# A change to a kernel

A Trainium2 kernel in raw Bass. Each change is traced through the code before it is run; then its result is given, and at the end why.

## The inputs

From the reference program:

~~~python
D_MODEL = 1024
BATCH = 1
SEQ = 256
DEPTH = 2
PLE_DIM = 256
N_MIXERS = 2
D_FF = 2816
FFN_HALF = 0.5
MLA_HEADS = 16
MLA_Q_RANK = 512
MLA_KV_RANK = 256
MLA_NOPE = 64
MLA_ROPE = 32
MLA_V = 64
ROPE_THETA = 10000.0
FOX_HEADS = 16
FOX_HEAD_DIM = 64
Q_BLOCK = 128
EPS = 1e-6
N_MLA_LAYERS = (DEPTH + N_MIXERS - 1) // N_MIXERS
N_FOX_LAYERS = DEPTH // N_MIXERS
DEPTH_2 = 1
BRANCH_W = D_MODEL // 2
POOL_WINDOWS = (2, 4, 8, 16)
N_POOL_GROUPS = len(POOL_WINDOWS)
POOL_GROUP_W = BRANCH_W // N_POOL_GROUPS
DILATED_GROUPS = ((128, 1), (512, 4), (2048, 16))
N_ATT_GROUPS = len(DILATED_GROUPS)
HEAD_DIM = 64
HEADS_PER_GROUP = BRANCH_W // HEAD_DIM
N_ATT_HEADS = N_ATT_GROUPS * HEADS_PER_GROUP
QKV_W = N_ATT_HEADS * HEAD_DIM
NUM_BUCKETS = 32
MAX_DISTANCE = 1024
IN_W = 2 * BRANCH_W + 3 * QKV_W + BRANCH_W + 2 * D_MODEL
RMS_EPS = 1e-6
NEG_INF = -1e30
_drawn_inputs = setup_inputs
def setup_inputs(seed=0):
    out = dict(first_inputs(seed))
    for name, value in second_inputs(seed + 1).items():
        if name != "x":
            out[name + "_2"] = value
    return out
def setup_inputs(seed=0):
    import zlib
    import numpy as np
    out = dict(_drawn_inputs(seed))
    spreads = {}
    factors = {'mla_g_q_lat': 3.292,
     'mla_g_qn': 3.404,
     'mla_g_kn': 3.43,
     'fox_g_qn': 3.068,
     'fox_g_kn': 2.706,
     'norm_gain_2': 3.971,
     'b_gate_2': 28.701,
     'rel_bias_2': 4.641,
     'pool_scale_2': 3.137}
    for name, (base, spread) in spreads.items():
        noise = np.random.default_rng([zlib.crc32(name.encode()), seed]).standard_normal(out[name].shape)
        drawn = base * np.exp(spread * noise) if base else spread * noise
        out[name] = __import__('jax').numpy.asarray(drawn.astype(out[name].dtype))
    for name, factor in factors.items():
        out[name] = (out[name] * factor).astype(out[name].dtype)
    return out
~~~

## The kernel

This version passes the check below. Parts that the changes do not touch are left out, as marked.

~~~python
from contextlib import ExitStack
import numpy as np
import concourse.bass as bass
from concourse import mybir
F32 = mybir.dt.float32
F32R = mybir.dt.float32r
BF16 = mybir.dt.bfloat16
I32 = mybir.dt.int32
ALU = mybir.AluOpType
ACT = mybir.ActivationFunctionType
AX = mybir.AxisListType.X
P = 128
# ... lines 13 to 19 left out
H = 16
QR, KVR, ROPE, NOPE = 512, 256, 32, 64
DQ = NOPE + ROPE
# ... lines 23 to 27 left out
RING = 4
GC = 2048
# ... lines 30 to 49 left out
def plan():
    sizes = {
# ... lines 52 to 55 left out
        "mla": (14, 12 + H, (H // 2 + 2, H // 2 + 2, H + 2, H + 1), (H + 2, H + 2, H + 2, H + 1)),
# ... lines 57 to 61 left out
    order = [("n0", "norm"), ("f0", "ffn_t"), ("n1", "norm"), ("mla", "mla"), ("n2", "norm"),
             ("f1", "ffn_p"), ("n3", "norm"), ("p0", "ple"), ("n4", "norm"), ("f2", "ffn"), ("n5", "norm"),
             ("fox", "fox"), ("n6", "norm"), ("f3", "ffn_p"), ("n7", "norm"), ("p1", "ple"), ("n8", "norm"),
             ("b2", "b2")]
    g = q = 0
    f, r = [0] * 4, [0] * 4
    at = {}
    for name, kind in order:
        at[name] = (g, q, tuple(f), tuple(r))
        dg, dq, df, dr = sizes[kind]
        g, q = g + dg, q + dq
        f = [a + b for a, b in zip(f, df)]
# ... lines 74 to 79 stand in the diff
HEADS = heads_at()
TABLE_AT = (2, 4, 6)
S_FILL = 10
OT_READS = tuple(HEADS["mla"][1][b] + H for b in range(4))
OT_FILLS = tuple(HEADS["mla"][0][b] + (H // 2, H // 2, H, H)[b] for b in range(4))
SHARE_FILLS = (2, 2, 1, 1)
B2_END = tuple(HEADS["b2"][1][b] + U_FILLS[b] + SHARE_FILLS[b] for b in range(4))
PAIRS = H // 2
MLA_KV, MLA_Q = (4, 7), (5, 6, 8, 9)
# ... lines 89 to 98 left out
def build(nc, I, out):
    with ExitStack() as ctx:
        def sem(name):
            return ctx.enter_context(nc.semaphore(name))
# ... lines 103 to 109 left out
        raw = sb("raw", [P, RING, GC])
        wh = sb("wh", [P, RING, GC], F32R)
        wl = sb("wl", [P, RING, GC], F32R)
# ... lines 113 to 141 left out
        fl = sb("fl", [P, 3, NT, H])
# ... lines 143 to 259 left out
        raw_in = [sem(f"raw_in{i}") for i in range(RING)]
# ... lines 261 to 264 left out
        hi_done = sem("hi_done")
        lo_done = sem("lo_done")
# ... lines 267 to 274 left out
        rstd_done = sem("rstd_done")
        xh_done = sem("xh_done")
        silu_done = sem("silu_done")
        ah_done = sem("ah_done")
        gate_done = sem("gate_done")
        lat_sq = sem("lat_sq")
        lat_rstd = sem("lat_rstd")
        lh_done = sem("lh_done")
        kv_ready = sem("kv_ready")
        h_half = sem("h_half")
# ... lines 285 to 290 stand in the diff
        heads_ss = sem("heads_ss")
        heads_rstd = sem("heads_rstd")
        heads_ready = sem("heads_ready")
        q_rotated = sem("q_rotated")
        max_done = sem("max_done")
        exp_done = sem("exp_done")
        rin_done = sem("rin_done")
        forget_exp = sem("forget_exp")
        forget_in = sem("forget_in")
        decay_out = sem("decay_out")
# ... lines 301 to 331 left out
        def columns(g):
            gm, gx = PLAN["mla"][0], PLAN["fox"][0]
# ... lines 334 to 337 left out
            return DK * H if g == gx + 2 else GC
# ... lines 339 to 341 left out
        def copy_kv(eng, fill, t, n):
# ... lines 343 to 345 left out
            for dst, part in ((dk, src[:, :, 0:NOPE]), (dv, src[:, :, NOPE:])):
                if eng is nc.scalar:
                    c = nc.scalar.activation(dst, part, ACT.Copy, scale=lrs[:, 1, t:t + 1])
# ... lines 349 to 352 left out
        def _(sp):
            def room(g, i=0):
                if g >= RING + 2:
                    sp.wait_ge(lo_done, g - RING - 1 + RING * i)
                elif g >= RING:
                    sp.wait_ge(piece_lo, 4 * (g - RING + 1))
            def fetch(g, parts, i=0):
                room(g, i)
                for dst, src in parts:
                    sp.dma_start(dst, src).then_inc(raw_in[g % RING], 16)
            def tall(g, w, row, col, n=512):
                dst = raw[:, g % RING, 0:4 * n].rearrange("p (k n) -> p k n", k=4)
                src = w[row:row + 512, col:col + n].rearrange("(k p) n -> p k n", p=P)
                fetch(g, [(dst[:, 2 * j:2 * j + 2, :], src[:, 2 * j:2 * j + 2, :]) for j in range(2)])
            def wide(g, w, row, col=0):
                dst = raw[:, g % RING, :].rearrange("p (k n) -> p k n", k=2)
                src = w[row:row + 256, col:col + D].rearrange("(k p) n -> p k n", p=P)
                fetch(g, [(dst[:, j:j + 1, :], src[:, j:j + 1, :]) for j in range(2)])
            def gate_up(g, w, k, c, i=0):
                dst = raw[:, g % RING, :].rearrange("p (k u n) -> p k u n", k=4, u=2)
                fetch(g, [(dst[:, :, j, :], w[512 * k:512 * k + 512, bass.ds(c * 256 + j * FF, 256)]
                           .rearrange("(k p) n -> p k n", p=P)) for j in range(2)], i)
            def ffn(name, w_in, w_out):
                g0 = PLAN[name][0]
                peel = 3 if g0 == 0 else 1
                for c in range(peel):
                    for k in range(2):
# ... lines 380 to 382 left out
                        for j in range(4 * k, 4 * k + 4):
                            sp.dma_start(raw[:, k, 512 * (j % 4):512 * (j % 4) + 512].rearrange("p (u n) -> p u n", u=2),
# ... lines 385 to 398 left out
            g = PLAN["mla"][0]
# ... lines 400 to 418 left out
            for n, c in enumerate(FOX_CHUNKS):
                for k in range(2):
                    tall(g + fox_group(n) + k, I["fox_w_in"][0], 512 * k, 512 * c)
                if n == 0:
                    dst = raw[:, (g + 2) % RING, 0:DK * H].rearrange("p (k n) -> p k n", k=DK)
# ... lines 424 to 442 left out
        def rows_ready(eng, r, t):
            if r == 0:
                eng.wait_ge(x_in[t], 16)
            elif r in (4, 8):
                eng.wait_ge(h_added, NT * (r // 4 - 1) + t + 1)
            else:
                q = {1: PLAN["f0"][1] + 12, 2: PLAN["mla"][1] + 11 + H, 3: PLAN["f1"][1] + 12,
# ... lines 450 to 469 left out
        OH = {"mla": 0, "fox": 4, "b2": 4 + PAIRS}
        @block.tensor
        def _(pe):
# ... lines 473 to 476 left out
            def wait_group(g, i=0):
                pe.wait_ge(lo_done, g - 1 + RING * i)
# ... lines 479 to 491 left out
            def tall_group(g, q, ah_, al_, k0, kts, n, first, last, x_wait=None):
                s = g % RING
                for k in range(kts):
# ... lines 495 to 497 left out
                    for t in range(NT):
                        mm = products(acc(q, t)[:, 0:n], ah_[:, k0 + k, t * P:(t + 1) * P],
                                      al_[:, k0 + k, t * P:(t + 1) * P],
                                      wh[:, s, k * n:(k + 1) * n], wl[:, s, k * n:(k + 1) * n],
# ... lines 502 to 661 left out
            def heads(ready):
# ... lines 663 to 701 left out
                def step(i):
# ... lines 703 to 710 left out
                def begin():
# ... lines 712 to 730 left out
            def turn_o(t, k):
                b, o = 2 * t + k % 2, (k // 2) * P
                pe.wait_ge(m_read[3], HEADS["mla"][1][3] + 2 * k + 2)
# ... lines 734 to 740 left out
            def o_high(k, first):
                wait_group(PLAN["mla"][0] + 10 + k // 2)
                pe.wait_ge(oh_done, OH["mla"] + k % 2 + 1)
# ... lines 744 to 816 left out
            begin, step = heads(mla_ready)
# ... lines 818 to 1188 left out
        def _(act):
            act.dma_start(ident[:, :], I["c_mats"][0]).then_inc(ident_in, 16)
            act.dma_start(gains[:, :], I["gains"]).then_inc(gains_in, 16)
            done = [2]
            def raw_at(g):
                return 32 * (g // RING + (g % RING >= 2))
            def piece(k):
                w = slice(512 * (k % 4), 512 * (k % 4) + 512)
                act.wait_ge(piece_in[k], 16)
                act.activation(wh[:, k // 4, w], raw[:, k // 4, w], ACT.Copy).then_inc(piece_hi, 1)
            def split(g, i=0):
                s, n = g % RING, columns(g)
                act.wait_ge(raw_in[s], raw_at(g) + 32 * i)
                if g >= RING:
                    act.wait_ge(w_used, g - RING + 1 + RING * i)
                act.activation(wh[:, s, 0:n], raw[:, s, 0:n], ACT.Copy).then_inc(hi_done, 1)
            def split_half(n):
                g = done[0]
                s, w = g % RING, slice(n * GC // 2, (n + 1) * GC // 2)
                act.wait_ge(raw_in[s], raw_at(g))
                act.wait_ge(w_used, g - RING + 1)
                e = act.activation(wh[:, s, w], raw[:, s, w], ACT.Copy)
                if n:
                    e.then_inc(hi_done, 1)
                    done[0] += 1
            def split_to(n):
                for g in range(done[0], min(n, NGROUPS)):
                    split(g)
                done[0] = max(done[0], min(n, NGROUPS))
            def split_halves():
                g = done[0]
                s = g % RING
                act.wait_ge(raw_in[s], raw_at(g))
                act.wait_ge(w_used, g - RING + 1)
                for n in range(2):
                    w = slice(n * GC // 2, (n + 1) * GC // 2)
                    act.activation(wh[:, s, w], raw[:, s, w], ACT.Copy).then_inc((hi_half, hi_done)[n], 1)
                done[0] += 1
# ... lines 1227 to 1230 left out
            def round_x(name, r, t, k):
# ... lines 1232 to 1238 left out
                act.activation(x_cols(xh, r, k, t), turned(r, k, t), ACT.Copy,
                               scale=gains[:, c:c + 1]).then_inc(xh_done, 1)
            def norm(name, r, before=None, gate=False):
                for t in range(NT):
# ... lines 1243 to 1250 left out
                    if r == 1 and t:
                        split_halves()
                        squares(r, 0)
                        split_to(done[0] + 1)
                        squares(r, 1)
                        continue
                    if r != 1 and t == (0 if r else NT - 1):
                        split_to(done[0] + 1)
# ... lines 1259 to 1263 left out
            def ffn(name, r):
                g0, q0, f0, _ = PLAN[name]
                def silus(c, i=0):
                    q, g = q0 + c, g0 + 2 * c + 1
                    for t in range(NT):
# ... lines 1269 to 1271 left out
                        act.activation(sg[:, c % 2, t, :], acc(q, t)[:, 0:256], ACT.Silu,
                                       scale=rstd[:, t:t + 1]).then_inc(silu_done, 1)
                def round_a(c, i=0):
                    b = c % 2
                    act.wait_ge(m_ready[b], f0[b] + c // 2 + 1 + i)
                    act.activation(ah[:, bass.ds(i * 4 + 2 * c, 2), :],
                                   M[:, b, :].rearrange("p (k n) -> p k n", k=2), ACT.Copy).then_inc(ah_done, 1)
# ... lines 1279 to 1294 left out
                done[0] = g0 + 2 * FCH + 2
                split_to(g0 + 2 * FCH + 3)
                round_a(FCH - 1)
                if name in ("f1", "f3"):
                    act.wait_ge(m_ready[2], f0[2] + 1)
                    act.activation(ph[:, :, :], M[:, 2, :].rearrange("p (k n) -> p k n", k=2), ACT.Copy)\
# ... lines 1301 to 1303 left out
            act.activation(rs[:, 0, 0:1], gains[:, 0:1], ACT.Copy)
# ... lines 1305 to 1309 left out
            g, q, f, r = PLAN["mla"]
            split_to(g + 4)
            for t in range(NT):
                tile_ready(act, q, t, g + 1)
                act.activation(lat[:, t, QR:QR + KVR], acc(q, t)[:, 0:KVR], ACT.Square, scale=scaled(1, t),
                               accum_out=lss[:, 1, t:t + 1]).then_inc(lat_sq, 1)
                act.activation(kpr[:, t, :], acc(q, t)[:, KVR:KVR + ROPE], ACT.Square, scale=rstd[:, t:t + 1],
                               accum_out=kss[:, t:t + 1]).then_inc(lat_sq, 1)
            def round_latents(ks):
                for k in ks:
                    act.wait_ge(m_ready[k // 2], f[k // 2] + 1)
                    c = G_QLAT + k
                    act.activation(lh[:, k, :], M[:, k // 2, (k % 2) * S:(k % 2 + 1) * S], ACT.Copy,
                                   scale=gains[:, c:c + 1]).then_inc(lh_done, 1)
# ... lines 1324 to 1326 left out
            for t in range(NT):
                tile_ready(act, q + 1, t, g + 3)
                act.activation(lat[:, t, 0:QR], acc(q + 1, t), ACT.Square, scale=rstd[:, t:t + 1],
# ... lines 1330 to 1345 left out
            def square_queries(c, t):
                w = slice(768 * c, 768 * c + 768)
                q = PLAN["mla"][1]
# ... lines 1349 to 1353 left out
            def queries(n):
# ... lines 1355 to 1357 left out
                act.activation(qn[:, 0, 384 * n:384 * n + 384], acc(fill, 0)[:, 0:384], ACT.Copy,
                               scale=lrs[:, 0, 0:1]).then_inc(acc_read[fill % 2], 1)
# ... lines 1360 to 1377 left out
            def heads():
                f, _ = HEADS["mla"]
                sq = PLAN["mla"][1] + S_FILL
                def copy_queries(i):
                    tb, tn = i % 2, i // 2
                    act.wait_ge(m_ready[tb], f[tb] + tn + 1)
                    if i >= 2:
                        act.wait_ge(acc_ready, sq + i - 1)
                    act.activation(qkT[0:DQ, i % 2, 0:S], M[0:DQ, tb, 0:S], ACT.Copy,
                                   scale=headg[0:DQ, 0:1]).then_inc(m_read[tb], 1)
                def exponentials(j):
                    act.wait_ge(max_done, j + 1)
                    if j >= 2:
                        act.wait_ge(m_ready[2], f[2] + j - 1)
                    for t, (a, b) in enumerate(((0, P), (P, 3 * P))):
                        act.activation(probs[:, j % 2, a:b], acc(sq + j, 0)[:, a:b], ACT.Exp,
                                       bias=nmx[:, t, j:j + 1], scale=hrs[:, t, j:j + 1],
                                       accum_out=rs[:, t, j:j + 1]).then_inc(acc_read[(sq + j) % 2], 1)
                def step(i):
                    if i < H:
                        copy_queries(i)
                    if 0 <= i - 1 < H:
                        exponentials(i - 1)
                def begin():
                    for i in range(3):
                        copy_queries(i)
                    exponentials(0)
                    copy_queries(3)
                    exponentials(1)
                    copy_queries(4)
                    exponentials(2)
                    square_queries(1, 0)
                    copy_queries(5)
                    exponentials(3)
                    square_queries(1, 1)
# ... lines 1413 to 1431 stand in the diff
            ffn("f1", 2)
            def ple(name, nname, r, after, r_after):
                g, q, _, _ = PLAN[name]
                def sigmoids(t):
                    for n in range(2):
                        tile_ready(act, q + n, t, g + 3)
                        act.activation(gate[:, t, 512 * n:512 * n + 512], acc(q + n, t), ACT.Sigmoid,
                                       scale=scaled(r, t)).then_inc(acc_read[(q + n) % 2], 1)
                norm(nname, r, lambda t: split_to(g + 4), True)
# ... lines 1441 to 1458 left out
            def even(i):
                if i < PAIRS:
                    act.wait_ge(m_ready[0], hf[0] + 2 * i + 1)
                    act.activation(qTf[:, :], M[:, 0, 0:S], ACT.Copy, scale=headg[:, 2:3]).then_inc(m_read[0], 1)
                if 0 <= i - 2 < PAIRS:
                    j = i - 2
                    act.wait_ge(m_ready[3], hf[3] + 2 * j + 2)
                    act.activation(of(j), M[:, 3, 0:S], ACT.Copy).then_inc(m_read[3], 1)
            def odd(i):
                if 0 <= i - 2 < PAIRS:
                    j = i - 2
                    act.wait_ge(m_read[2], hr[2] + 2 * j + 2)
                    act.activation(oh[:, j, :], of(j), ACT.Copy).then_inc(oh_done, 1)
                j = i - 1
                if 0 <= j < PAIRS:
                    act.wait_ge(m_ready[3], hf[3] + 2 * j + 1)
                    act.activation(pTf[:, 1, :], M[:, 3, 0:3 * P], ACT.Copy).then_inc(m_read[3], 1)
                if i < PAIRS:
                    for lane in range(2):
                        act.wait_ge(m_read[lane], hr[lane] + 2 * i + 2)
                        for t, (a, b) in enumerate(((0, P), (P, 3 * P))):
                            part = prf[:, i % 2, lane, a:b]
                            e = act.activation(part, part, ACT.Exp, scale=-1.0, bias=nmx[:, t, 2 * i + lane:2 * i + lane + 1],
# ... lines 1482 to 1487 left out
            for n, c in enumerate(FOX_CHUNKS):
                w, fill = fox_group(n), q + fox_fill(n)
                for k in range(2 if n else 0):
                    split_to(g + w + k + 3)
                    if n == 1 and k == 0:
                        act.wait_ge(m_read[3], r[3] + 1)
                        act.activation(fl[:, 1, :, :], fl[:, 0, :, :], ACT.Abs).then_inc(forget_exp, 1)
                        act.wait_ge(forget_exp, 1)
                        act.activation(fl[:, 1, :, :], fl[:, 1, :, :], ACT.Exp, scale=-1.0).then_inc(forget_exp, 1)
                        act.wait_ge(forget_exp, 2)
                        act.activation(fl[:, 1, :, :], fl[:, 1, :, :], ACT.Ln, bias=1.0).then_inc(forget_exp, 1)
                    for half in range(2):
                        attend((w + k, half))
                for t in range(NT):
# ... lines 1502 to 1504 left out
                    if c < 4:
# ... lines 1506 to 1508 left out
                        act.activation(sqf[:, m % 2, t, :], acc(fill, t), ACT.Square,
                                       scale=scaled(5, t)).then_inc(heads_sq, 1)
                    else:
                        act.activation(vf[:, t, 512 * (c - 4):512 * (c - 3)], acc(fill, t), ACT.Copy,
                                       scale=rstd[:, t:t + 1]).then_inc(acc_read[fill % 2], 1)
                    if n == 0:
                        if t == 0:
                            act.wait_ge(acc_read[q % 2], acc_reads(q - 2))
                        act.activation(qf[:, t, 0:512], acc(q, t), ACT.Copy).then_inc(acc_read[q % 2], 1)
            for n in range(FOX_REST, 2 * PAIRS + 4):
                (odd if n % 2 else even)(n // 2)
                if n in FOX_SPLITS:
                    split_to(g + 16 + FOX_SPLITS.index(n))
# ... lines 1522 to 1527 left out
            def even(i):
                if i < NU:
                    n = 256 if UNITS[i][0] == 0 else 512
                    act.wait_ge(m_ready[0], hf[0] + 2 * i + 1)
                    act.activation(qT2[:, 0:n], M[:, 0, 0:n], ACT.Copy, scale=HD ** -0.5).then_inc(m_read[0], 1)
                if i:
                    act.wait_ge(m_ready[3], hf[3] + i)
                    act.activation(pT2[:, 1, :], M[:, 3, :], ACT.Copy).then_inc(m_read[3], 1)
# ... lines 1536 to 1556 left out
            for c, (what, j) in enumerate(B2_CHUNKS):
                fill = q + B2_FILL[c]
                for k in range(2):
# ... lines 1560 to 1567 left out
                    if w == B2_COMBINE + 1:
                        act.wait_ge(shares, 1)
                        part = cmb[:, 1, :].rearrange("p (t g h) -> p t g h", t=NT, g=G3)
                        for n in range(G3):
                            act.activation(wide[n].rearrange("p t (h d) -> p t h d", d=HD),
                                           part[:, :, n, :].unsqueeze(3).to_broadcast([P, NT, H8, HD]), ACT.Copy)\
                               .then_inc(share_wide, 1)
                    if w == B2_COMBINE + 6:
                        pf = q + B2_YBT
                        for b in range(2):
                            act.wait_ge(acc_read[pf % 2], acc_reads(pf) - 1 + b)
                            act.activation(ybh[:, 2 * b:2 * b + 2, :], yt[:, 2 * b:2 * b + 2, :], ACT.Copy)\
                               .then_inc(oh_done, 1)
                    if k == 1:
                        for t in range(NT):
                            if what in ("q", "v"):
                                tile_ready(act, fill, t, g + w)
                                act.activation(qkv[:, j % 2, 0 if what == "q" else 2, t, :], acc(fill, t),
                                               ACT.Copy, scale=scaledp(t)).then_inc(acc_read[fill % 2], 1)
                            elif what in ("a_gate", "b_gp"):
                                tile_ready(act, fill, t, g + w)
                                act.activation((s_a if what == "a_gate" else s_b)[:, t, :], acc(fill, t),
                                               ACT.Silu, scale=scaledp(t)).then_inc(acc_read[fill % 2], 1)
                            elif what == "g":
# ... lines 1592 to 1596 left out
                if c == 10:
                    pf = q + B2_POOL
                    for t in range(NT):
                        tile_ready(act, pf, t, None)
                        act.activation(plT[:, 2 * t:2 * t + 2, :],
                                       acc(pf, t).rearrange("p (k n) -> p k n", k=2), ACT.Copy)\
                           .then_inc(acc_read[pf % 2], 1)
                if c == 12:
                    pf = q + B2_YAT
                    for k in range(4):
                        act.wait_ge(acc_ready, pf + 1)
                        act.activation(yah[:, k, :], acc(pf, k // 2)[:, (k % 2) * S:(k % 2 + 1) * S], ACT.Copy,
                                       scale=gains[:, G_POOL + k:G_POOL + k + 1]).then_inc(oh_done, 1)
            split_to(g + 39)
            for b in range(4):
# ... lines 1612 to 1615 left out
                act.activation(zh[:, b % 2::2, t * P:(t + 1) * P], M[:, b, :].rearrange("p (k n) -> p k n", k=4),
                               ACT.Copy).then_inc(oh_done, 1)
# ... lines 1618 to 1624 left out
            act.activation(hn[:, 1, 0:512], hn[:, 1, 0:512], ACT.Copy, scale=scaled(9, 1)).then_inc(y_done, 1)
# ... lines 1626 to 1628 left out
        def _(dve):
            done = [2]
# ... lines 1631 to 1633 left out
                ins.then_inc(v_step, 1)
                dve.wait_ge(v_step, steps[0])
            def piece(k):
                w = slice(512 * (k % 4), 512 * (k % 4) + 512)
                dve.wait_ge(piece_hi, k + 1)
                dve.tensor_tensor(wl[:, k // 4, w], raw[:, k // 4, w], wh[:, k // 4, w].bitcast(F32), ALU.subtract)\
                   .then_inc(piece_lo, 1)
            def split(g, i=0):
                s, n = g % RING, columns(g)
# ... lines 1643 to 1656 stand in the diff
                dve.wait_ge(hi_done, g - 1)
                e = dve.tensor_tensor(wl[:, s, w], raw[:, s, w], wh[:, s, w].bitcast(F32), ALU.subtract)
                if n:
                    e.then_inc(lo_done, 1)
                    done[0] += 1
            def split_to(n):
                for g in range(done[0], min(n, NGROUPS)):
                    split(g)
                done[0] = max(done[0], min(n, NGROUPS))
            def split_halves():
                g = done[0]
                s = g % RING
                for n in range(2):
                    w = slice(n * GC // 2, (n + 1) * GC // 2)
                    if n:
                        dve.wait_ge(hi_done, g - 1)
                    dve.tensor_tensor(wl[:, s, w], raw[:, s, w], wh[:, s, w].bitcast(F32), ALU.subtract)\
                       .then_inc((lo_half, lo_done)[n], 1)
                done[0] += 1
            def rest_x(name, r, t, k, n):
                dve.wait_ge(xh_done, NT * DK * r + n + 1)
                c = NORM_GAIN[r] + k
                dve.scalar_tensor_tensor(x_cols(xl, r, k, t), turned(r, k, t), gains[:, c:c + 1],
                                         x_cols(xh, r, k, t).bitcast(F32),
                                         ALU.mult, ALU.subtract).then_inc(m_read[place(r, k, t)[0]], 1)
# ... lines 1682 to 1691 left out
            def angles_reduced():
# ... lines 1693 to 1700 left out
                link(dve.tensor_scalar(turns[:, :, :], turns[:, :, :], big, None, ALU.add))
                link(dve.tensor_scalar(turns[:, :, :], turns[:, :, :], -big, None, ALU.add))
# ... lines 1703 to 1705 left out
                for part in (c1, c2, c3):
                    link(dve.scalar_tensor_tensor(ang[:, :, :], turns[:, :, :], -part, ang[:, :, :],
                                                  ALU.mult, ALU.add))
                link(dve.tensor_scalar(rc[:, 0, :, :], ang[:, :, :], float(np.pi / 2), None, ALU.add))
                link(dve.tensor_scalar(wrap[:, :, :], rc[:, 0, :, :], float(np.pi), -2.0 * float(np.pi),
                                       ALU.is_gt, ALU.mult))
                link(dve.tensor_tensor(rc[:, 0, :, :], rc[:, 0, :, :], wrap[:, :, :], ALU.add))
# ... lines 1713 to 1715 left out
            def head_constants():
# ... lines 1717 to 1720 left out
                for n, scale in enumerate((DQ ** -0.5, 1.0, -HD ** -0.5, 1.0)):
                    rows = HD if n < 2 else P
                    link(dve.tensor_scalar(headg[0:rows, n:n + 1], hraw[0:rows, n:n + 1], scale, None, ALU.mult))
# ... lines 1724 to 1736 left out
            def residual(q, g, scale, t):
                for n in range(2):
                    tile_ready(dve, q + n, t, g)
                    part = h[:, t, 512 * n:512 * n + 512]
                    dve.scalar_tensor_tensor(part, acc(q + n, t), scale, part, ALU.mult, ALU.add)\
                       .then_inc(acc_read[(q + n) % 2], 1)
            def next_norm(name, r, q, g, scale, more=1):
                if name == "n1":
                    at = TURN_AT[name]
                    residual(q, g, scale, 0)
                    for k in range(DK):
                        if k == at:
                            residual(q, g, scale, 1)
# ... lines 1750 to 1754 left out
                for t in range(NT):
                    residual(q, g, scale, t)
                    if t and more == 2:
                        dve.wait_ge(hi_done, done[0] - 1)
                        split_halves()
                        split_to(done[0] + 1)
                    rest(name, r, t)
                if more == 1:
                    split_to(done[0] + more)
            def ffn(name, r, after):
# ... lines 1765 to 1773 left out
                def rest_a(c, i=0):
                    b = c % 2
                    dve.wait_ge(ah_done, base + c + 1 + 2 * i)
                    dve.tensor_tensor(al[:, bass.ds(i * 4 + 2 * c, 2), :], pair(M[:, b, :]),
                                      ah[:, bass.ds(i * 4 + 2 * c, 2), :].bitcast(F32), ALU.subtract)\
# ... lines 1779 to 1794 left out
                done[0] = g0 + 2 * FCH + 2
                split_to(g0 + 2 * FCH + 3)
                rest_a(FCH - 1)
                if name in ("f1", "f3"):
                    dve.wait_ge(ph_done, 1 if name == "f1" else 2)
                    dve.tensor_tensor(pl[:, :, :], pair(M[:, 2, :]), ph[:, :, :].bitcast(F32), ALU.subtract)\
# ... lines 1801 to 1815 left out
            g, q, f, r = PLAN["mla"]
# ... lines 1817 to 1822 left out
            def rest_latents(ks):
                for k in ks:
# ... lines 1825 to 1827 left out
                    e = dve.scalar_tensor_tensor(ll[:, k, :], M[:, k // 2, (k % 2) * S:(k % 2 + 1) * S],
                                                 gains[:, c:c + 1], lh[:, k, :].bitcast(F32),
                                                 ALU.mult, ALU.subtract)
                    if k % 2:
                        e.then_inc(m_read[k // 2], 1)
            def rotate(eng, x1, x2, table, tmp, ln):
                for n, (x, c) in enumerate(((x1, 0), (x2, 1), (x1, 2), (x2, 3))):
                    ln(eng.tensor_tensor(tmp[n], x, table[c], ALU.mult))
                ln(eng.tensor_tensor(x1, tmp[0], tmp[1], ALU.subtract))
                ln(eng.tensor_tensor(x2, tmp[2], tmp[3], ALU.add))
# ... lines 1838 to 1846 left out
            def sum_keys(c, t):
                dve.wait_ge(heads_sq, 2 * NT * c + t + 1)
                o = hss[:, 2 + t, 8 * c:8 * c + 8]
                link(dve.tensor_reduce(o, heads3(sqb[:, t, 1024 * c:1024 * c + 512], NOPE), AX, ALU.add))
                dve.tensor_scalar(o, o, kss[:, t:t + 1], None, ALU.add).then_inc(heads_ss, 1)
            def sum_queries(c, t):
                dve.wait_ge(heads_sq, 2 * NT * c + NT + t + 1)
                dve.tensor_reduce(hss[:, t, 8 * c:8 * c + 8], heads3(sqb[:, t, 768 * c:768 * c + 768], DQ),
                                  AX, ALU.add).then_inc(heads_ss, 1)
# ... lines 1856 to 1899 left out
            def heads():
                f, r = HEADS["mla"]
                sq = PLAN["mla"][1] + S_FILL
# ... lines 1903 to 1933 left out
                def step(i):
# ... lines 1935 to 1942 left out
                def begin():
# ... lines 1944 to 1965 left out
                return begin, step
            def rest_rows(done, banks):
                for b in banks:
                    t = b // 2
                    dve.wait_ge(oh_done, done + b + 1)
                    dve.tensor_tensor(xl[:, b % 2::2, t * P:(t + 1) * P],
                                      M[:, b, :].rearrange("p (k n) -> p k n", k=4),
                                      xh[:, b % 2::2, t * P:(t + 1) * P].bitcast(F32), ALU.subtract)\
                       .then_inc(m_read[b], 1)
            def matrix_out(g, q, r, nname):
# ... lines 1976 to 1979 left out
                split_to(done[0] + 1)
                rest(nname, r, 1)
            begin, step = heads()
            begin()
            for i in range(6, H + 3):
                if i == H + 2:
                    rest_rows(OH["mla"], range(1))
                step(i)
                if i == 6:
# ... lines 1989 to 1998 stand in the diff
            def ple(name, nname, r, after):
                g, q, _, _ = PLAN[name]
                def embed(t, n, between=None):
                    fill = q + 2 + n
                    if t == 0:
                        dve.wait_ge(acc_ready, fill + 1)
                    elif n == 0:
                        dve.wait_ge(proj_ready, 1 if name == "p0" else 2)
                    else:
# ... lines 2008 to 2015 left out
                    e = dve.tensor_tensor(h[:, t, cols], h[:, t, cols], gate[:, t, cols], ALU.add)
                    if n:
                        e.then_inc(h_added, 1)
                    elif name == "p1":
# ... lines 2020 to 2036 left out
                split_to(done[0] + 1)
# ... lines 2038 to 2042 left out
            def sum_heads(m):
                for t in range(NT):
                    dve.wait_ge(heads_sq, 8 + 2 * m + t + 1)
                    dve.tensor_reduce(hss[:, t, 8 * (m % 2):8 * (m % 2) + 8], heads3(sqf[:, m % 2, t, :], HD),
                                      AX, ALU.add).then_inc(heads_ss, 1)
# ... lines 2048 to 2060 left out
            def part_at(n):
                if n - 1 in FOX_SPLITS:
                    split_half(0)
                    if n == FOX_SPLITS[-1] + 1:
                        split_half(1)
                elif n - 2 in FOX_SPLITS[:-1]:
                    split_half(1)
# ... lines 2068 to 2077 left out
            def odd(i):
# ... lines 2079 to 2085 left out
                if i < PAIRS:
# ... lines 2087 to 2090 left out
                    for lane in range(2):
# ... lines 2092 to 2094 left out
                        dve.tensor_tensor_reduce(pv[:, 0:P], M[:, lane, 0:P], decay[:, 1, head, :], 1.0, 3.0e38,
                                                 ALU.add, ALU.min, nmx[:, 0, head:head + 1])
                        dve.tensor_tensor_reduce(pv[:, P:3 * P].rearrange("p (t k) -> p t k", t=NT),
                                                 M[:, lane, P:3 * P].rearrange("p (t k) -> p t k", t=NT),
                                                 decay[:, :, head, :], 1.0, 3.0e38,
                                                 ALU.add, ALU.min, nmx[:, 1, head:head + 1])\
# ... lines 2101 to 2105 left out
                if 0 <= i - 2 < PAIRS:
                    j = i - 2
                    dve.wait_ge(oh_done, OH["fox"] + j + 1)
                    dve.tensor_tensor(ol[:, j, :], of(j), oh[:, j, :].bitcast(F32), ALU.subtract).then_inc(ol_done, 1)
# ... lines 2110 to 2120 left out
            for t in range(NT):
                e = dve.scalar_tensor_tensor(fl[:, 0, t, :], M[:, 3, t * H:(t + 1) * H], scaled(5, t), bf[:, :],
                                             ALU.mult, ALU.add)
            e.then_inc(m_read[3], 1)
            for n in range(1, 6):
                m = n - n // 3
                for k in range(2):
# ... lines 2128 to 2130 left out
                    if w == 3:
                        dve.wait_ge(forget_exp, 3)
                        for t in range(NT):
                            dve.scalar_tensor_tensor(fl[:, 2, t, :], fl[:, 0, t, :], 0.0, fl[:, 1, t, :],
                                                     ALU.min, ALU.subtract).then_inc(forget_in, 1)
                    if w == 4:
                        dve.wait_ge(m_ready[3], f[3] + 2)
                        dve.tensor_copy(fl[:, 0, :, :], M[:, 3, 0:2 * H].rearrange("p (t h) -> p t h", t=NT))\
# ... lines 2139 to 2162 left out
            def odd(i):
                if i < NU:
                    grp, n = UNITS[i]
                    for lane in range(2):
# ... lines 2167 to 2170 left out
                        if grp == 0:
# ... lines 2172 to 2174 left out
                            e = dve.tensor_tensor(pv, sc, wv, ALU.add)
                            pv = pv.rearrange(by, t=NT)
                        else:
# ... lines 2178 to 2182 left out
                            e = dve.tensor_tensor(pv, sc, wv.unsqueeze(2).to_broadcast([P, 2, NT, P]), ALU.add)
# ... lines 2184 to 2198 left out
            def combine():
# ... lines 2200 to 2208 left out
                for j in range(G3):
                    e = dve.tensor_tensor(c_in[:, :, j, :], low, nm[:, :, j, :], ALU.subtract)
# ... lines 2211 to 2213 left out
                link(dve.tensor_tensor(den, c_in[:, :, 0, :], c_in[:, :, 1, :], ALU.add))
                link(dve.tensor_tensor(den, den, c_in[:, :, 2, :], ALU.add))
# ... lines 2216 to 2219 left out
            def share(j):
                for b in range(2):
# ... lines 2222 to 2225 left out
                    if j:
# ... lines 2227 to 2229 left out
                        e = dve.tensor_tensor(to, to, o, ALU.add)
                    e.then_inc(m_read[m], 1)
            def gate_outputs():
# ... lines 2233 to 2238 left out
                for b in range(2):
                    dve.wait_ge(oh_done, OH["b2"] + 4 + b + 1)
                    dve.tensor_tensor(ybl[:, 2 * b:2 * b + 2, :], yt[:, 2 * b:2 * b + 2, :],
                                      ybh[:, 2 * b:2 * b + 2, :].bitcast(F32), ALU.subtract).then_inc(yb_done, 1)
            for c, (what, j) in enumerate(B2_CHUNKS):
                fill = q + B2_FILL[c]
                for k in range(2):
# ... lines 2246 to 2266 left out
                    if k == 1:
                        for t in range(NT):
# ... lines 2269 to 2272 left out
                            elif what == "g":
                                tile_ready(dve, fill, t, g + w)
                                dve.wait_ge(bg_in, 16)
                                dve.scalar_tensor_tensor(gts[:, t, 512 * j:512 * j + 512], acc(fill, t),
                                                         scaledp(t), bg[:, j, :], ALU.mult, ALU.add)\
# ... lines 2278 to 2285 left out
                if c == 12:
                    pf = q + B2_YAT
                    for k in range(4):
                        if k % 2 == 0:
                            dve.wait_ge(oh_done, OH["b2"] + k + 2)
                        e = dve.scalar_tensor_tensor(yal[:, k, :],
                                                     acc(pf, k // 2)[:, (k % 2) * S:(k % 2 + 1) * S],
                                                     gains[:, G_POOL + k:G_POOL + k + 1],
                                                     yah[:, k, :].bitcast(F32), ALU.mult, ALU.subtract)
# ... lines 2295 to 2305 left out
            for t in range(NT):
                for n in range(2):
# ... lines 2308 to 2313 left out
                    e = dve.tensor_tensor(mg[:, t, cols], mg[:, t, cols], orev[:, n, :], ALU.add)
# ... lines 2315 to 2317 left out
                for b in (2 * t, 2 * t + 1):
                    dve.wait_ge(oh_done, OH["b2"] + 6 + b + 1)
                    dve.tensor_tensor(zl[:, b % 2::2, t * P:(t + 1) * P],
                                      M[:, b, :].rearrange("p (k n) -> p k n", k=4),
                                      zh[:, b % 2::2, t * P:(t + 1) * P].bitcast(F32), ALU.subtract)\
# ... lines 2323 to 2329 left out
            for n, cols in enumerate(halves):
# ... lines 2331 to 2334 left out
                dve.tensor_tensor(h[:, 1, cols], acc(q + B2_OUT + n, 1), h[:, 1, cols], ALU.add)\
# ... lines 2336 to 2342 left out
        def _(pool):
# ... lines 2344 to 2348 left out
            def inverse_rms(dst, src, n, width, signal):
                link(pool.tensor_scalar(dst, src, 1.0 / width, EPS, ALU.mult, ALU.add))
# ... lines 2351 to 2374 left out
            for c in range(2):
# ... lines 2376 to 2378 left out
                for t in range(NT):
                    for n in (2 * c, 2 * c + 1):
                        fill = PLAN["mla"][1] + MLA_Q_FILL[n]
# ... lines 2382 to 2387 left out
                    for m, (x, j) in enumerate(((x1, 0), (x2, 1), (x1, 2), (x2, 3))):
                        e = pool.tensor_tensor(m4[m], x, tb[j], ALU.mult)
                    link(e)
                    pool.tensor_tensor(x1, m4[0], m4[1], ALU.subtract)
                    e = pool.tensor_tensor(x2, m4[2], m4[3], ALU.add)
                    if t:
                        e.then_inc(q_rotated, 1)
                    else:
                        link(e)
# ... lines 2397 to 2402 stand in the diff
            for j in range(NRUN):
                pool.dma_start(scratch[:, j, :, :], bass.AP(compact, 128 * j, [[TAB, H8], [0, RUN], [1, 128]]))\
                    .then_inc(table_wide, 16)
            for r in range(2, 6):
                norm(r)
            for c in range(4):
                for t in range(NT):
                    pool.wait_ge(heads_ss, 8 + 2 * c + t + 1)
                    o = hrs[:, t, 8 * (c % 2):8 * (c % 2) + 8]
                    link(pool.tensor_scalar(o, hss[:, t, 8 * (c % 2):8 * (c % 2) + 8], 1.0 / HD, EPS,
                                            ALU.mult, ALU.add))
# ... lines 2414 to 2474 left out
            link(pool.tensor_scalar(ssqh[:, 0:1], ssqh[:, 0:1], 1.0 / D, EPS, ALU.mult, ALU.add))
            pool.wait_ge(sq_done, NT * 9 + 2)
            link(pool.tensor_scalar(rstd[:, 1:2], ssqh[:, 1:2], 1.0 / D, ssqh[:, 0:1], ALU.mult, ALU.add))
# ... lines 2478 to 2525 left out
    feed, I = {}, {}
    for name, a in arrays.items():
        feed[f"in_{name}_dram"] = a
        I[name] = nc.dram_tensor(f"in_{name}_dram", a.shape, mybir.dt.from_np(a.dtype), kind="ExternalInput").ap()
# ... lines 2530 to 2533 left out
~~~

## The check

Each version is built for the chip and then run in the instruction-level simulator with its race detector on. The run must end, and the outputs must be finite and agree with the reference within bounds. A version can fail by a data race, a semaphore race, a deadlock, NaN or inf, wrong values, a read of memory that it has not written, or a refusal by the build. The simulator fills memory that was never written with NaN and refuses most reads of bytes that still belong to an earlier tile. The race detector takes semaphore waits and drains, with what follows from them, as order. Queue order serves between TensorE's matmuls and transposes, except in the row-tile case below; on another engine it does not order a compute instruction's write after an earlier compute instruction's read, whatever the distance. It also counts as data races, when nothing orders them, two engines on one PSUM bank and 32-partition quadrant, reads included; two matmuls from different row tiles of one tiling mode into one bank and quadrant; and two Pool instructions in which different Q7 cores both read or both write the same 16 partitions, the cores being counted from each operand's start partition. A wait on an engine's compute instruction covers its earlier compute instructions. Most reads of SBUF or PSUM bytes last written under another tensor's name are refused, padding included.

## Change 1, to the kernel above

~~~diff
--- before.py
+++ after.py
@@ -74,6 +74,7 @@
         r = [a + b for a, b in zip(r, dr)]
     return at, g
 PLAN, NGROUPS = plan()
+LANDED_AT = (12, 16, 18)
 def heads_at():
     before = {"mla": (1, 1, 1, 0), "fox": (0, 0, 0, 3), "b2": (0, 0, 0, 2)}
     return {n: tuple([a + b for a, b in zip(PLAN[n][x], before[n])] for x in (2, 3)) for n in before}
@@ -285,6 +286,8 @@
         out_half = sem("out_half")
         sq_half = sem("sq_half")
         early_y = sem("early_y")
+        neg_done = sem("neg_done")
+        wl_in = [sem(f"wl_in{i}") for i in range(3)]
         hi_half = sem("hi_half")
         lo_half = sem("lo_half")
         heads_sq = sem("heads_sq")
@@ -1413,19 +1416,25 @@
                     split_half(0)
                     exponentials(4)
                     split_half(1)
-                return begin, step
+                def step_weights(i):
+                    m, n = (i - 6) // 4, i % 2
+                    if i % 4 < 2 and i < 14:
+                        split_half(n)
+                    elif i < 16:
+                        s, w = (g + 11 + m) % RING, slice(n * GC // 2, (n + 1) * GC // 2)
+                        act.activation(wl[:, s, w], raw[:, s, w], ACT.Copy, scale=-1.0).then_inc(neg_done, 1)
+                return begin, step, step_weights
             def round_rows(fills):
                 for b in range(4):
                     act.wait_ge(m_ready[b], fills[b] + 1)
                     t = b // 2
                     act.activation(xh[:, b % 2::2, t * P:(t + 1) * P], M[:, b, :].rearrange("p (k n) -> p k n", k=4),
                                    ACT.Copy).then_inc(oh_done, 1)
-            begin, step = heads()
+            begin, step, step_weights = heads()
             begin()
             for i in range(6, H + 1):
                 step(i)
-                if i < 10:
-                    split_half(i % 2)
+                step_weights(i)
             round_rows(OT_FILLS)
             split_to(g + 16)
             norm("n2", 2)
@@ -1643,14 +1652,10 @@
                 dve.wait_ge(hi_done, g - 1 + RING * i)
                 dve.tensor_tensor(wl[:, s, 0:n], raw[:, s, 0:n], wh[:, s, 0:n].bitcast(F32), ALU.subtract)\
                    .then_inc(lo_done, 1)
-            def split_quarter(n):
-                g = done[0]
-                s, w = g % RING, slice(n * GC // 4, (n + 1) * GC // 4)
-                dve.wait_ge(hi_done, g - 1)
-                e = dve.tensor_tensor(wl[:, s, w], raw[:, s, w], wh[:, s, w].bitcast(F32), ALU.subtract)
-                if n == 3:
-                    e.then_inc(lo_done, 1)
-                    done[0] += 1
+            def landed(n):
+                dve.wait_ge(wl_in[n], 16)
+                dve.memset(fl[:, 0, 0, 0:1], 0.0).then_inc(lo_done, 1)
+                done[0] += 1
             def split_half(n):
                 g = done[0]
                 s, w = g % RING, slice(n * GC // 2, (n + 1) * GC // 2)
@@ -1989,10 +1994,8 @@
                     scale_keys(1, 1)
                 elif i == 7:
                     sum_queries(1, 1)
-                elif i >= 8:
-                    split_quarter((i - 8) % 4)
-                if i == H + 2:
-                    split_quarter(3)
+                if i in LANDED_AT:
+                    landed(LANDED_AT.index(i))
             rest_rows(OH["mla"], range(1, 4))
             matrix_out(g + 10, q + 10 + H, 2, "n2")
             ffn("f1", 2, "n3")
@@ -2397,6 +2400,10 @@
                 for t in range(NT):
                     pool.wait_ge(heads_ss, 2 * NT * c + NT + t + 1)
                     inverse_rms(hrs[:, t, 8 * c:8 * c + 8], hss[:, t, 8 * c:8 * c + 8], 8, DQ, heads_rstd)
+            for n in range(3):
+                pool.wait_ge(neg_done, 2 * n + 2)
+                s = (PLAN["mla"][0] + 11 + n) % RING
+                pool.dma_start(wl[:, s, :], raw[:, s, :], accum_op=ALU.add).then_inc(wl_in[n], 16)
             pool.wait_ge(m_ready[3], PLAN["n2"][2][3])
             pool.wait_ge(table_out, 16)
             pool.dma_start(p_n[:, :, :], I["p"][0, 0].rearrange("(t p) n -> p t n", p=P)).then_inc(p_in, 16)
~~~

### Trace

**Step 1, the hunks.**
1. `LANDED_AT = (12, 16, 18)`: a module constant for DVE trips.
2. New semaphores `neg_done` and `wl_in[0..2]`.
3. ACT: `step_weights` replaces `if i < 10: split_half(i % 2)`. It writes `wl` from `raw` with scale -1 and increments `neg_done`.
4. DVE: `split_quarter` goes. `landed(n)` waits on `wl_in[n]`, memsets `fl[:, 0, 0, 0:1]`, and increments `lo_done` and `done[0]`.
5. DVE loop: twelve quarter subtracts go; `landed` is called at i = 12, 16, 18.
6. Pool: three accumulating DMAs `raw` → `wl`, each after `neg_done >= 2n + 2`, incrementing `wl_in[n]` by 16.

**Step 2, ACT by hand.** The branch is `if i % 4 < 2 and i < 14`.
- i = 6, 7 (6 % 4 = 2, 3): negate, m = 0, slot (g+11) % 4, halves 0 and 1; `neg_done` 1, 2.
- i = 8, 9: `split_half(0)`, `split_half(1)`.
- i = 10, 11: m = 1, slot of g+12; `neg_done` 3, 4.
- i = 12, 13: split halves.
- i = 14, 15: m = 2, slot of g+13; `neg_done` 6.
- i = 16: nothing, since `i < 16` is false.

Which group does the split in `begin` take? Three groups are split (begin, 8–9, 12–13), as before (begin, 6–7, 8–9). The start value of `done[0]` is set in lines left out. The old DVE loop also took three: quarters at 8–11, 12–15, and 16, 17, 18 plus the extra `split_quarter(3)`. `o_high` uses g+10 to g+13, so the last three fit g+11 to g+13. Then each negation follows the split of its own group: begin g+11, negate; split g+12, negate; split g+13, negate.

**Step 3, arithmetic.** Is -raw + raw not zero? `wl` is declared `F32R`, as is `wh`, and `wh` is made by the same Copy from `raw`. The write of -raw is therefore rounded to -hi, and adding float32 `raw` gives raw - hi, the value the old `ALU.subtract` wrote. The negation does not read `wh`, so it needs no order against the split for its value.

**Step 4, the DMA operands.** The source is [128, 2048] float32 in SBUF, the destination [128, 2048] float32r in SBUF. The Trainium skill's page on DMA ties both accumulate and cast to GpSimd, and says a float32r destination always casts; the queue here is `pool`, so each feature is on its engine. Each destination element is named once. Would the source be rounded before the add, leaving lo = 0? The Trainium skill does not say in which order cast and add happen; this stays the open point. Rounding of the sum leaves the same lo as before.

**Step 5, other access to the accumulated bytes.** That page warns that an accumulate loses any write landing in between. The writers of slot `wl` are ACT's two halves, both covered by `neg_done >= 2n + 2`, and then the DMA. DVE no longer subtracts into g+11 to g+13. The earlier tenant g+7 (g+8, g+9) was read by PE; ACT's `split_half` of the same group waits `w_used >= g - RING + 1` before ACT negates. The next writer is DVE's split of g+15, behind `hi_done`, whose ACT split waits for PE's use of g+11. Ordered on both sides.

**Step 6, reads of `raw`.** ACT and the DMA read it. SP refills the slot through `room`, `sp.wait_ge(lo_done, g - RING - 1 + RING * i)`: for g+15 that is g+10, the value reached once g+11 is done (two early groups use pieces). `landed(0)` gives it after `wl_in[0] >= 16`; the full 16 means all data landed. Both readers are behind that wait.

**Step 7, the removed wait.** `dve.wait_ge(hi_done, g - 1)` used to bring the `wh` write under `lo_done`. PE's `wait_group` waits on `lo_done` only. The new chain is ACT split, later ACT negate (`neg_done`), Pool DMA, `wl_in`, DVE memset, `lo_done`. A wait on an ACT instruction covers ACT's earlier ones, so `wh` is still covered.

**Step 8, counts.** `landed` raises `lo_done` and `done[0]` by one each, three times, as the quarters did. `lo_done` stays a DVE-only counter here; `neg_done` is ACT-only; each DMA in flight has its own `wl_in`. No wait can be met by a mixture of increments.

**Step 9, deadlock.**
- `landed(0)` at i = 12 needs ACT trip 7, whose `exponentials(6)` wants `max_done` 7.
- `landed(1)` at 16 needs trip 11, `max_done` 11.
- `landed(2)` at 18 needs trip 15, `max_done` 15. The body of DVE's `step` is left out, but `landed(2)` comes after `step(18)`.

Pool's waits come after its `heads_ss` work, and what follows is for n2 and later. Could PE stall at `o_high` before DVE reaches trip 16? It also waits `oh_done`, which ACT raises in `round_rows` after its whole loop; bank 0 needs the turned rows up to k = 6, hence `m_read[3]` at 14 reads. The third group became ready after `step(18)` before as well. No cycle shows in the printed lines.

**Step 10, the memset.** `fl` is printed only in the fox part, long after, where DVE writes `fl[:, 0, t, :]` before ACT reads it. Do the three memsets race with one another? They write the same bytes and nobody reads them there. Between trips 12, 16 and 18 DVE takes part in the head pipeline, whose waits follow from its intervening increments; the exact lines for 17 and 18 are left out. The memset is an fp32 SBUF write, legal on DVE.

**Step 11, names and space.** `g` in `step_weights` is the mla value when called; `heads()` now returns three and is unpacked into three. Four more semaphores are small against the 256 on the core, of which some are reserved, though the total cannot be formed. No SBUF grows.

**Step 12, weighing.** No ordering fault appears. The riskiest access is the accumulating DMA into `wl`: it is ordered by `pool.wait_ge(neg_done, 2 * n + 2)` before and `dve.wait_ge(wl_in[n], 16)` after. What remains is the float32r accumulate itself, which could be refused or round first (wrong values). The forecast is a pass, with that reserve.

Verdict before the run: it passes the check (chance of passing: 66 in 100).

### Result

The version passed the check. It also gave the right result on a Trainium2 chip.

## Why change 1 passed

A near version failed with a semaphore race:

~~~text
SemaphoreRace: DVE (I-8905) waits for semaphore $154 wl_in >= 16, which can be met by Pool (I-10359) (incremented it to 16) and also by Pool (I-10361) (incremented it to 32): on hardware the wait may pass after either.
~~~

From that version to this one:

~~~diff
--- before.py
+++ after.py
@@ -288,5 +288,5 @@
         early_y = sem("early_y")
         neg_done = sem("neg_done")
-        wl_in = sem("wl_in")
+        wl_in = [sem(f"wl_in{i}") for i in range(3)]
         hi_half = sem("hi_half")
         lo_half = sem("lo_half")
@@ -1654,5 +1654,5 @@
                    .then_inc(lo_done, 1)
             def landed(n):
-                dve.wait_ge(wl_in, 16 * n)
+                dve.wait_ge(wl_in[n], 16)
                 dve.memset(fl[:, 0, 0, 0:1], 0.0).then_inc(lo_done, 1)
                 done[0] += 1
@@ -1996,5 +1996,5 @@
                     sum_queries(1, 1)
                 if i in LANDED_AT:
-                    landed(LANDED_AT.index(i) + 1)
+                    landed(LANDED_AT.index(i))
             rest_rows(OH["mla"], range(1, 4))
             matrix_out(g + 10, q + 10 + H, 2, "n2")
@@ -2404,5 +2404,5 @@
                 pool.wait_ge(neg_done, 2 * n + 2)
                 s = (PLAN["mla"][0] + 11 + n) % RING
-                pool.dma_start(wl[:, s, :], raw[:, s, :], accum_op=ALU.add).then_inc(wl_in, 16)
+                pool.dma_start(wl[:, s, :], raw[:, s, :], accum_op=ALU.add).then_inc(wl_in[n], 16)
             pool.wait_ge(m_ready[3], PLAN["n2"][2][3])
             pool.wait_ge(table_out, 16)
~~~

The riskiest place is the completion signal of the three accumulating DMAs into `wl`. Pool waits only for ACT before each one, `pool.wait_ge(neg_done, 2 * n + 2)`; nothing makes it wait for the previous DMA to land, so two can be in flight. The line that keeps this right is `.then_inc(wl_in[n], 16)`, matched by `dve.wait_ge(wl_in[n], 16)`: each semaphore has one incrementer and one threshold.

The near version put all three on one `wl_in` and waited for 16, 32 and 48. Its message names the DVE wait for 16, which Pool (I-10359) can meet by raising it to 16 and Pool (I-10361) by raising it to 32. The Trainium skill's DMA page gives the hardware reason: up to 16 SDMA engines each post their own +1, so early completions of a later DMA can fill the count before an earlier one has landed; it asks for one semaphore per in-flight slot. `lo_done` could then rise over a half-accumulated `wl` slot. That outcome was not run on the chip.

The other link holds too: `wh` is still covered, because ACT splits a group before negating it, and a wait on an ACT instruction covers its earlier ones.

The trace in hindsight. Step 8 decided it: "each DMA in flight has its own `wl_in`", which is exactly the difference from the near version, though it does not spell out the partial increments. The recounts hold: negations at trips 6–7, 10–11 and 14–15, thresholds 2, 4 and 6, `lo_done` at g+10 for g+11, and `max_done` 7, 11 and 15.

Step 4's doubt is settled as to legality: the float32r accumulate builds and runs. Its result stays within the check's bounds and is right on the chip; the cast order itself is not shown. Steps 2, 9 and 10 rest partly on left-out lines (the start of `done[0]`, DVE's `step`); the run found no deadlock or race there.

To carry over. When a compute step is replaced by several DMAs that can be in flight together, check that each has its own completion semaphore and that its consumer waits for the full 16, unless a wait separates one DMA's landing from the next one's issue, or every wait on a shared semaphore is for the total of all of them.
